# A change to a kernel

A Trainium2 kernel in Tile for eight cores. Each change is traced through the code before it is run; then its result is given, and at the end why.

## The inputs

From the reference program:

~~~python
D_MODEL = 1024
BATCH = 1
SEQ = 1024
DEPTH = 1
CHUNK = 64
N_META = 16
EPS = 1e-6
ATT_HEADS = 8
ATT_KV_HEADS = 2
ATT_HEAD_DIM = 64
WINDOW = 128
WINDOW_CHUNKS = WINDOW // CHUNK
GLA_HEADS = 4
GLA_DK = 64
GLA_DV = 128
GLA_GATE_RANK = 16
GLA_GATE_TEMP = 16.0
D_FF = 2816
ATT_Q = ATT_HEADS * ATT_HEAD_DIM
ATT_KV = ATT_KV_HEADS * ATT_HEAD_DIM
GLA_QK = GLA_HEADS * GLA_DK
GLA_V = GLA_HEADS * GLA_DV
SPLITS = (ATT_Q, ATT_KV, ATT_KV, GLA_QK, GLA_QK, GLA_V, GLA_V, GLA_GATE_RANK, D_MODEL, D_MODEL)
D_IN = ATT_Q + 2 * ATT_KV + 2 * GLA_QK + 2 * GLA_V + GLA_GATE_RANK + 2 * D_MODEL
kernel_name = "hybrid_swa_sink_alibi_gla_macaron_meta"
_drawn_inputs = setup_float32
def setup_float32(seed: int = 0) -> dict:
    key = jax.random.key(0)
    ks = jax.random.split(key, 24)
    f32 = jnp.float32
    def nrm(k, shape, scale):
        return jax.random.normal(k, shape, f32) * scale
    def gain(k, shape):
        return 1.0 + 0.02 * jax.random.normal(k, shape, f32)
    return {
        "x": nrm(ks[0], (BATCH, SEQ, D_MODEL), 1.0),
        "meta_tokens": nrm(ks[1], (N_META, D_MODEL), 1.0),
        "ffn1_norm": gain(ks[2], (DEPTH, D_MODEL)),
        "ffn1_w_gate": nrm(ks[3], (DEPTH, D_MODEL, D_FF), D_MODEL ** -0.5),
        "ffn1_w_up": nrm(ks[4], (DEPTH, D_MODEL, D_FF), D_MODEL ** -0.5),
        "ffn1_w_down": nrm(ks[5], (DEPTH, D_FF, D_MODEL), D_FF ** -0.5),
        "mix_norm": gain(ks[6], (DEPTH, D_MODEL)),
        "w_in": nrm(ks[7], (DEPTH, D_MODEL, D_IN), D_MODEL ** -0.5),
        "gla_gate_w": nrm(ks[8], (DEPTH, GLA_GATE_RANK, GLA_QK), GLA_GATE_RANK ** -0.5),
        "gla_gate_b": nrm(ks[9], (DEPTH, GLA_QK), 0.1),
        "gla_out_norm": gain(ks[10], (DEPTH, GLA_DV)),
        "att_sinks": nrm(ks[11], (DEPTH, ATT_HEADS), 1.0),
        "w_branch_att": nrm(ks[12], (DEPTH, ATT_Q, D_MODEL), ATT_Q ** -0.5),
        "w_branch_gla": nrm(ks[13], (DEPTH, GLA_V, D_MODEL), GLA_V ** -0.5),
        "w_out": nrm(ks[14], (DEPTH, D_MODEL, D_MODEL), D_MODEL ** -0.5),
        "ffn2_norm": gain(ks[15], (DEPTH, D_MODEL)),
        "ffn2_w_gate": nrm(ks[16], (DEPTH, D_MODEL, D_FF), D_MODEL ** -0.5),
        "ffn2_w_up": nrm(ks[17], (DEPTH, D_MODEL, D_FF), D_MODEL ** -0.5),
        "ffn2_w_down": nrm(ks[18], (DEPTH, D_FF, D_MODEL), D_FF ** -0.5),
        "final_norm": gain(ks[19], (D_MODEL,)),
    }
def setup_float32(seed=0):
    import zlib
    import numpy as np
    out = dict(_drawn_inputs(seed))
    spreads = {}
    factors = {'ffn1_norm': 5.711,
     'mix_norm': 4.098,
     'gla_gate_b': 3.993,
     'gla_out_norm': 8.0,
     'att_sinks': 64.0,
     'ffn2_norm': 20.742,
     'final_norm': 8.045}
    for name, (base, spread) in spreads.items():
        noise = np.random.default_rng([zlib.crc32(name.encode()), seed]).standard_normal(out[name].shape)
        drawn = base * np.exp(spread * noise) if base else spread * noise
        out[name] = __import__('jax').numpy.asarray(drawn.astype(out[name].dtype))
    for name, factor in factors.items():
        out[name] = (out[name] * factor).astype(out[name].dtype)
    return out
def setup_inputs():
    return {k: jnp.asarray(v).astype(jnp.bfloat16) for k, v in setup_float32(0).items()}
~~~

## The kernel

This version passes the check below. Parts that the changes do not touch are left out, as marked.

~~~python
import numpy as np
from concourse import bass, mybir
from concourse.libnrt import (
    PhysicalAddress,
    get_dma_mask_from_physical,
    logical_to_physical_core_id,
)
F32 = mybir.dt.float32
BF16 = mybir.dt.bfloat16
AF = mybir.ActivationFunctionType
ALU = mybir.AluOpType
ET = mybir.EngineType
# ... lines 13 to 30 left out
def _mask_between(arm, src, dst):
    base = arm.logical - arm.logical % 8
    s = logical_to_physical_core_id(base + src, arm.node_id_4, trn_type="TRN2")
    d = logical_to_physical_core_id(base + dst, arm.node_id_4, trn_type="TRN2")
    return get_dma_mask_from_physical(s, d)
def _bits(mask):
    return bin(mask).count("1")
def kernel(tc, ins, outs):
    nc = tc.nc
    out = outs[0]
    PE, ACT, DVE, POOL, SP = nc.tensor, nc.scalar, nc.vector, nc.gpsimd, nc.sync
    q = np.arange(128)[:, None]
    kk = np.arange(256)[None, :]
    dist = np.zeros((128, 272), np.float32)
    dist[:, :256] = np.abs(q + 128 - kk)
    mask = np.zeros((128, 272), np.float32)
    mask[:, :256] = np.where(((q < 64) & (kk >= 192)) | ((q >= 64) & (kk < 64)), NEG, 0.0)
# ... lines 48 to 54 stand in the diff
    rk = np.zeros((8, 128, 24), np.float32)
    for r in range(8):
        rk[r, :, 0] = NEG if r == 0 else 0.0
        rk[r, :, 1:8] = (np.arange(7) < r).astype(np.float32)[None, :]
        rk[r, :, 8:24] = (np.arange(16) % 8 != 0).astype(np.float32)[None, :]
    rk_d = nc.inline_tensor(rk, name="k_rk")
    pool_w = tc.sbuf_pool(name="wts", bufs=1)
    pool_a = tc.sbuf_pool(name="act", bufs=1)
    pool_p = tc.psum_pool(name="ps", bufs=1)
    with pool_w as W, pool_a as A, pool_p as P, tc.manual_schedule():
        def sb(shape, dt, tag, bufs=1):
            return A.tile(shape, dt, tag=tag, name=tag, bufs=bufs)
        def ps():
            return P.tile([128, 512], F32, tag="mm", name="mm", bufs=6)
        def pt():
            return P.tile([128, 8, 128], BF16, tag="tr", name="tr", bufs=2)
        bulk = []
        def after(inst, other):
            tc.add_manual_dep(
                inst, other.name,
                mybir.DependencyInfo(mybir.DependencyClass.Sync, mybir.DependencyReason.DATA), reason="pace the weight stream",
            )
        marks = {}
        def wload(dst, src, depth=DEPTH):
            d = SP.dma_start(out=dst, in_=src)
            if len(bulk) >= depth:
                after(d.ins, bulk[-depth])
            bulk.append(d.ins)
        x = ins["x"]
# ... lines 84 to 86 left out
        def wview(n):
            return tuple(ins[f"ffn{n}_w_{w}"][0].rearrange("(k p) n -> p k n", p=128) for w in ("gate", "up", "down"))
        g_d, u_d, d_d = wview(1)
        xin = sb([128, 2, 1024], BF16, "t4")
# ... lines 91 to 97 stand in the diff
        SP.dma_start(out=wg[:, :, 0:256], in_=g_d[:, :, 0:256])
        pid_s = SP.partition_id()
# ... lines 100 to 112 stand in the diff
        wis = [wt([128, 8, b - a], "wi%d" % i, "wi%d" % i) for i, (a, b) in enumerate(sect)]
        def wi(k, c0, c1):
            for t, (a, b) in zip(wis, sect):
                if a <= c0 and c1 <= b:
                    return t[:, k, c0 - a : c1 - a]
            raise ValueError((c0, c1))
        for a, b in ((256, 512), (512, 768), (768, 1024), (1024, 1408)):
            wload(wg[:, :, a:b], g_d[:, :, a:b])
            wload(wu[:, :, a:b], u_d[:, :, a:b])
        for a, b in ((0, 3), (3, 6), (6, 9), (9, 11)):
            wload(wd[:, a:b, :], d_d[:, a:b, :])
# ... lines 124 to 131 stand in the diff
        SP.dma_start(out=goutt[:], in_=ins["gla_out_norm"][0].partition_broadcast(128))
        gft = sb([128, 1024], BF16, "gft")
        wi_d = ins["w_in"][0].rearrange("(k p) n -> p k n", p=128)
        for i, (t, (a, b)) in enumerate(zip(wis, sect)):
            marks["wi%d" % i] = len(bulk)
# ... lines 137 to 141 left out
        wo = mo[:, 0:8192].rearrange("p (k n) -> p k n", k=8)
        wba = mb[:, 0:4096].rearrange("p (k n) -> p k n", k=4)
# ... lines 144 to 146 left out
        gts = extra(mo, 0, 16)
        att = extra(mo, 2048, 4)
        ya = extra(mo, 2560, 4)
        pT = extra(mb, 0, 16).rearrange("p (s h) n -> p s h n", s=2)
# ... lines 151 to 163 stand in the diff
        w2 = []
        for tag, f0, nf in (("wi1", 0, 3), ("wi2", 3, 2), ("wi3", 5, 2), ("wi4", 7, 4)):
            t = wt([128, 8, 2, nf * 128], tag, "w2_%d" % f0)
            for i, w_ in enumerate((g_d2, u_d2)):
# ... lines 168 to 172 left out
        marks["wd2"] = len(bulk)
        for a, b in ((0, 3), (3, 6), (6, 9), (9, 11)):
            wload(wd2[:, a:b, :], d_d2[:, a:b, :])
        SP.dma_start(out=gft[:], in_=ins["final_norm"][:].partition_broadcast(128))
        rcv1 = sb([128, 8, 144], BF16, "rcv1")
        kvp = sb([128, 256], BF16, "kvp")
        mine = sb([128, 260], BF16, "mine")
        every = sb([128, 8, 260], BF16, "every")
        xg2 = sb([128, 2, 8, 128], BF16, "xg2")
# ... lines 182 to 187 left out
        with cc_guard as cc:
            sem = list(cc.sems)
            def pair_send(pieces):
                for arm in tc.SwitchCoreId([ET.Pool], n=256):
                    me = arm.logical % 8
                    pa, mask_ = _target(arm, me ^ 1)
                    for dst, src, s in pieces:
                        cc.remote_dma(dst, src, remote_sem=s, pid=pa.pnc, routing_id=pa.rid, dma_engine_mask=mask_)
                for dst, src, s in pieces:
                    cc.wait_inc(s, 16, acquire=[dst])
            def ring_send(dst, src, s):
                for arm in tc.SwitchCoreId([ET.Pool], n=256):
                    me = arm.logical % 8
                    pa, mask_ = _target(arm, (me + 1) % 8)
                    cc.remote_dma(dst, src, remote_sem=s, pid=pa.pnc, routing_id=pa.rid, dma_engine_mask=mask_)
                    cc.wait_inc(s, _bits(_mask_between(arm, (me + 7) % 8, me)), acquire=[dst])
            ones_b = sb([128, 128], BF16, "ones_b")
            POOL.memset(ones_b[:], 1.0)
            mhalf = sb([128, 16], F32, "mhalf")
            POOL.memset(mhalf[:], -0.5)
            eps1 = sb([128, 1], F32, "eps1")
            POOL.memset(eps1[:], EPS)
            ss = sb([128, 3], F32, "ss")
            DVE.memset(ss[:], 1.0)
            def powrs(dst, src, n, width):
                t = sb(list(src.shape), F32, "powt", bufs=2)
                POOL.tensor_scalar(out=t[:], in0=src, scalar1=1.0 / n, scalar2=EPS, op0=ALU.mult, op1=ALU.add)
# ... lines 215 to 221 stand in the diff
                PE.matmul(dst, ones_f[0:n, :], dg[0:n, 0:n], start=True, stop=True)
            junk = sb([128, 1024], BF16, "u")
            rst = sb([128, 3], F32, "rst")
            xg = sb([128, 8, 272], BF16, "t3")
            h1 = sb([128, 8, 144], F32, "h1")
            def bc(col, n):
                return col.unsqueeze(2).to_broadcast([128, 4, n])
            px = [pt(), pt()]
            pxm = P.tile([128, 8, 128], BF16, tag="mm", name="pxm", bufs=6)
            ptv = P.tile([128, 8, 128], BF16, tag="mm", name="ptv", bufs=6)
            for t in range(2):
# ... lines 233 to 240 stand in the diff
            for k in range(8):
                PE.transpose(pxm[:, k, 0:16], metai[:, k * 128 : (k + 1) * 128], ident[0:16, 0:16])
            for a in (0, 4):
                DVE.tensor_tensor(out=xg[:, a : a + 4, 256:272], in0=pxm[:, a : a + 4, 0:16], in1=bc(gcol[:, a : a + 4], 16), op=ALU.mult)
            ACT.activation(out=junk[0:16], in_=metai[:], func=AF.Square, accum_out=ss[0:16, 2:3])
            powrs(rst[:], ss[:], 1024, 3)
            ACT.activation(out=h1[:, :, 0:128], in_=px[0][:], func=AF.Copy)
            ACT.activation(out=h1[:, :, 128:144], in_=pxm[:, :, 0:16], func=AF.Copy)
            hT = sb([128, 11, 272], BF16, "hT")
            def ffn_mm(p, wgu, i, f, rhs_of, c0, c1):
                for k in range(8):
                    PE.matmul(p[:, c0:c1], wgu(i, k, f), rhs_of(k), start=(k == 0), stop=(k == 7))
            def ffn_act(pg, pu, n, r, hdst):
                tg = sb([128, 272], F32, "sc", bufs=3)
                DVE.tensor_tensor(out=tg[:, 0:n], in0=pg[:, 0:n], in1=r, op=ALU.mult)
                sg = sb([128, 272], BF16, "sg", bufs=2)
                ACT.activation(out=sg[:, 0:n], in_=tg[:, 0:n], func=AF.Silu)
                su = sb([128, 272], BF16, "su", bufs=2)
# ... lines 259 to 262 left out
            for f in range(11):
                pg, pu = ps(), ps()
# ... lines 265 to 269 left out
                if f == 1:
                    p_ = P.tile([128, 512], F32, tag="tr", name="trf", bufs=2)
# ... lines 272 to 274 left out
                    rb1 = sb([128, 272], F32, "kcat")
                    DVE.tensor_copy(out=rb1[:], in_=p_[:, 0:272])
                    ffn_act(*first[0], 272, rb1[:], hT[:, 0, :])
                ffn_act(pg, pu, 272, rb1[:], hT[:, f, :])
            sbd = sb([128, 2, 2, 256], BF16, "t9")
            POOL.memset(sbd[:], 0.0)
            bias = sb([128, 8, 272], BF16, "t4")
# ... lines 282 to 289 stand in the diff
                for f in range(11):
                    PE.matmul(p_[:, 0:144], wd[:, f, m * 128 : (m + 1) * 128], hT[:, f, 128:272], start=(f == 0), stop=(f == 10))
                gate_i = ACT.activation(out=snd1[:, m, :], in_=p_[:, 0:144], func=AF.Copy)
                DVE.tensor_tensor(out=h1[:, m, 128:144], in0=p_[:, 128:144], in1=h1[:, m, 128:144], op=ALU.add)
                DVE.scalar_tensor_tensor(out=bias[:, m, :], in0=dist_t, scalar=-(2.0 ** -(m + 1)), in1=msk[:], op0=ALU.mult, op1=ALU.add)
# ... lines 295 to 297 left out
            after(bulk[marks["wi3"]], gate_i.ins)
            u = sb([128, 8, 144], BF16, "u")
            sq = sb([128, 8, 144], BF16, "sq")
            for a in (0, 4):
                POOL.tensor_tensor(out=h1[:, a : a + 4, :], in0=h1[:, a : a + 4, :], in1=rcv1[:, a : a + 4, :], op=ALU.add)
            for m in range(8):
                p_ = ps()
                for f in range(11):
                    PE.matmul(p_[:, 0:128], wd[:, f, m * 128 : (m + 1) * 128], hT[:, f, 0:128], start=(f == 0), stop=(f == 10))
                DVE.tensor_tensor(out=h1[:, m, 0:128], in0=p_[:, 0:128], in1=h1[:, m, 0:128], op=ALU.add)
# ... lines 308 to 310 left out
            def pst():
                return P.tile([128, 512], F32, tag="tr", name="trf", bufs=2)
# ... lines 313 to 335 left out
            def proj_fm(dst, cols, n0, n1):
                for k in range(8):
                    PE.matmul(dst, cols(k), u[:, k, n0:n1], start=(k == 0), stop=(k == 7))
            def proj_tm(dst, c0, c1, t0, t1):
                for k in range(8):
                    PE.matmul(dst, u[:, k, t0:t1], wi(k, c0, c1), start=(k == 0), stop=(k == 7))
            def wcols(c0, c1):
                return lambda k: wi(k, c0, c1)
            pga = ps()
            proj_fm(pga[0:16, 0:144], wcols(2304, 2320), 0, 144)
            pk = ps()
            proj_fm(pk[:, 0:144], wcols(512, 640), 0, 144)
            p_ss = sumsq(sq, 144)
            c1 = rstd_cols(p_ss, 144)
            for b in range(2):
                proj_fm(pk[:, 144 + b * 144 : 288 + b * 144], wcols(1024 + b * 128, 1152 + b * 128), 0, 144)
            proj_tm(pga[:, 144:272], 640, 768, 0, 128)
            p_ = rstd_rows(c1, 144)
            rb = sb([128, 144], F32, "rb")
            DVE.tensor_copy(out=rb[:], in_=p_[:, 0:144])
# ... lines 356 to 388 stand in the diff
                        out=kcat[t * 64 : t * 64 + 64, g, 128:272], in0=pk[g * 64 : g * 64 + 64, 0:144],
                        in1=rb[g * 64 : g * 64 + 64, :], op=ALU.mult,
# ... lines 391 to 401 stand in the diff
            enb = sb([128, 2, 144], F32, "az")
            ed = sb([128, 2, 144], F32, "ed")
            cb4 = cb[:, :, 0:128].rearrange("p b (c n) -> p b c n", c=2)
# ... lines 405 to 437 stand in the diff
            for b in range(2):
# ... lines 439 to 474 stand in the diff
                    gate_i = DVE.scalar_tensor_tensor(
                        out=mine[rows, b * 128 : 128 + b * 128], in0=kv0[rows, b, :], scalar=eb[rows, b, 127:128],
                        in1=pk1[rows, b * 256 + h * 128 : b * 256 + (h + 1) * 128], op0=ALU.mult, op1=ALU.add,
# ... lines 478 to 501 stand in the diff
                    c0 = 2320 + (q4 * 4 + i) * 128
                    proj_fm(p_[:, i * 128 : (i + 1) * 128], wcols(c0, c0 + 128), 0, 128)
                return p_
            def gates_out(q4, p_):
# ... lines 506 to 547 stand in the diff
            wgt = sb([128, 2, 8], F32, "wgt")
            POOL.memset(ball[:], 0.0)
            ebv = every[:, 0:7, 256:260].rearrange("p j c -> p c j")
            wmask = rkt[:, 1:8].unsqueeze(1).to_broadcast([128, 2, 7])
            DVE.tensor_tensor(out=ball[:, :, 1:8], in0=ebv[:, 0:2], in1=ebv[:, 2:4], op=ALU.add)
            DVE.tensor_tensor(out=ball[:, :, 1:8], in0=ball[:, :, 1:8], in1=wmask, op=ALU.mult)
            DVE.tensor_tensor_scan(
                out=pref[:].rearrange("p b j -> p (b j)"), data0=rkt[:, 8:24], data1=ball[:].rearrange("p b j -> p (b j)"),
                initial=0.0, op0=ALU.mult, op1=ALU.add,
# ... lines 557 to 562 stand in the diff
            for j in range(7):
                for b in range(2):
                    DVE.scalar_tensor_tensor(
                        out=S[:, b, :], in0=every[:, j, b * 128 : (b + 1) * 128], scalar=wgt[:, b, j + 1 : j + 2], in1=S[:, b, :],
                        op0=ALU.mult, op1=ALU.add,
                    )
            for h in range(2):
                rows = slice(h * 64, h * 64 + 64)
                cols = slice(h * 128, h * 128 + 128)
                ACT.activation(out=sbd[rows, 0, :, cols], in_=S[rows, :, :], func=AF.Copy)
                for b in range(2):
                    DVE.scalar_tensor_tensor(
# ... lines 575 to 596 stand in the diff
            for b in range(2):
                p_ = ps()
                for c in range(2):
                    PE.matmul(p_[c * 64 : (c + 1) * 64, 0:256], qe[:, b, c * 64 : (c + 1) * 64], sbd[:, c, b, :], start=True, stop=False, skip_group_check=True)
                for hh in range(2):
                    h = 2 * b + hh
                    PE.matmul(p_[:, hh * 128 : (hh + 1) * 128], att[:, h, :], gv[:, h * 128 : (h + 1) * 128], start=False, stop=(hh == 1), skip_group_check=True)
                for hh in range(2):
                    junk2 = sb([128, 128], BF16, "su", bufs=2)
# ... lines 606 to 650 stand in the diff
            wf2 = lambda i, k, f: w2[f][0][:, k, i, w2[f][1] * 128 : (w2[f][1] + 1) * 128]
            own = lambda k: xg2[:, 0, k, :]
            par_ = lambda k: xg2[:, 1, k, :]
            both = lambda k: xg2[:, :, k, :]
            first = []
            for f in range(3):
                pg, pu = ps(), ps()
                ffn_mm(pg, wf2, 0, f, own, 0, 128)
                ffn_mm(pu, wf2, 1, f, own, 0, 128)
                first.append((pg, pu))
                if f == 0:
                    c2 = rstd_cols(sumsq(sq2, 128), 128)
                if f == 1:
                    p_ = rstd_rows(c2, 128)
# ... lines 665 to 678 stand in the diff
                if f < 3:
                    pg, pu = first[f]
                    ffn_mm(pg, wf2, 0, f, par_, 128, 256)
                    ffn_mm(pu, wf2, 1, f, par_, 128, 256)
                else:
                    pg, pu = ps(), ps()
# ... lines 685 to 687 left out
            snd2 = sb([128, 2, 512], BF16, "t10")
            for n in range(2):
                p_ = ps()
                for f in range(11):
                    PE.matmul(p_[:], hT2[:, f, 128:256], wd2[:, f, n * 512 : (n + 1) * 512], start=(f == 0), stop=(f == 10))
                ACT.activation(out=snd2[:, n, :], in_=p_[:], func=AF.Copy)
            pair_send([(rcv2[:, n, :], snd2[:, n, :], sem[n]) for n in range(2)])
            y = sb([128, 2, 512], F32, "t3")
            yg = sb([128, 2, 512], F32, "t4")
# ... lines 697 to 706 left out
                junk3 = sb([128, 512], BF16, "t2")
# ... lines 708 to 731 left out
~~~

## The check

Each version is built for the chip and then run in the instruction-level simulator with its race detector on. The run must end, and the outputs must be finite and agree with the reference within bounds. A version can fail by a data race, a semaphore race, a deadlock, NaN or inf, wrong values, a read of memory that it has not written, or a refusal by the build. The simulator fills memory that was never written with NaN and refuses most reads of bytes that still belong to an earlier tile. Tile gives a tile its slot at its first write; tiles of one tag take their slots in the order in which the code first writes them, while other ready work may be reordered; a deadlock over slots is found when the kernel is built.

## Change 1, to the kernel above

~~~diff
--- before.py
+++ after.py
@@ -48,7 +48,8 @@
     caus = ((q <= np.arange(128)[None, :]) & (q // 64 == np.arange(128)[None, :] // 64)).astype(np.float32)
     reset = np.ones((128, 2, 144), np.float32)
     reset[:, :, [0, 64, 128]] = 0.0
-    cst = np.concatenate([dist, mask, caus, reset.reshape(128, 288)], axis=1)
+    blk = (q // 16 == np.arange(8)[None, :]).astype(np.float32)
+    cst = np.concatenate([dist, mask, caus, reset.reshape(128, 288), blk], axis=1)
     import ml_dtypes
     cst_d = nc.inline_tensor(cst.astype(ml_dtypes.bfloat16), name="k_cst")
     id_d = nc.inline_tensor(np.eye(128).astype(ml_dtypes.bfloat16), name="k_id")
@@ -91,7 +92,7 @@
         metai = sb([16, 1024], BF16, "t8")
         identt = sb([128, 128], BF16, "ident")
         ident = identt[:]
-        rowsv = sb([26, 128], BF16, "rowsv")
+        rowsv = sb([24, 128], BF16, "rowsv")
         pid_a = ACT.partition_id()
         ACT.dma_start(out=xin[:, 1, :], in_=x[0, bass.ds(((pid_a + 1) % 2) * 128, 128), :])
         SP.dma_start(out=identt[:], in_=id_d[:, :])
@@ -100,13 +101,14 @@
         SP.dma_start(out=xin[:, 0, :], in_=x[0, bass.ds((pid_s % 2) * 128, 128), :])
         SP.dma_start(out=wu[:, :, 0:256], in_=u_d[:, :, 0:256])
         POOL.dma_start(out=metai[:], in_=ins["meta_tokens"][:, :])
-        for i, (nm, a, b) in enumerate((("ffn1_norm", 0, 8), ("mix_norm", 8, 16), ("ffn2_norm", 16, 24), ("gla_gate_b", 24, 26))):
+        for i, (nm, a, b) in enumerate((("ffn1_norm", 0, 8), ("mix_norm", 8, 16), ("ffn2_norm", 16, 24))):
             POOL.dma_start(out=rowsv[a:b, :], in_=ins[nm][0].rearrange("(k p) -> k p", p=128))
-        cstt = sb([128, 960], BF16, "cst")
+        cstt = sb([128, 968], BF16, "cst")
         dist_t = cstt[:, 0:272]
         mask_t = cstt[:, 272:544]
         caus_t = cstt[:, 544:672]
         reset_t = cstt[:, 672:960]
+        blk_t = cstt[:, 960:968]
         def wt(shape, tag, name):
             return W.tile(shape, BF16, tag=tag, name=name)
         sect = ((1792, 2320), (512, 1280), (1280, 1792), (0, 512), (2320, 3344), (3344, 4368))
@@ -124,8 +126,9 @@
         rkt = sb([128, 24], F32, "rkt")
         SP.dma_start(out=rkt[:], in_=rk_d[bass.ds(pid_s, 1), :, :].rearrange("o p f -> (o p) f"))
         SP.dma_start(out=cstt[:], in_=cst_d[:, :])
-        gatew = sb([16, 256], BF16, "gatew")
-        SP.dma_start(out=gatew[:], in_=ins["gla_gate_w"][0])
+        gatew = sb([17, 256], BF16, "gatew")
+        SP.dma_start(out=gatew[0:16, :], in_=ins["gla_gate_w"][0])
+        SP.dma_start(out=gatew[16:17, :], in_=ins["gla_gate_b"][:, :])
         sinkt = sb([128, 8], BF16, "sinkt")
         SP.dma_start(out=sinkt[:], in_=ins["att_sinks"][0].partition_broadcast(128))
         goutt = sb([128, 128], BF16, "goutt")
@@ -151,13 +154,13 @@
         yb = extra(mb, 2048, 4)
         og = extra(mb, 2560, 4)
         wba_d = ins["w_branch_att"][0].rearrange("(g j p) n -> g p j n", g=2, j=4)
+        marks["wb"] = len(bulk)
         wload(wba[0:64], wba_d[0])
         wload(wba[64:128], wba_d[1])
         wbg_d = ins["w_branch_gla"][0].rearrange("(k p) n -> p k n", p=128)
         wo_d = ins["w_out"][0].rearrange("(k p) n -> p k n", p=128)
         for a in (0, 2):
             wload(wbg[:, a : a + 2], wbg_d[:, a : a + 2])
-        marks["wo"] = len(bulk)
         for a in (0, 2, 4, 6):
             wload(wo[:, a : a + 2], wo_d[:, a : a + 2])
         g_d2, u_d2, d_d2 = wview(2)
@@ -215,7 +218,7 @@
                 POOL.tensor_tensor(out=dst, in0=t[:], in1=mhalf[0 : src.shape[0], 0:width], op=ALU.pow)
             ones_f = sb([128, 128], F32, "ones_f")
             POOL.memset(ones_f[:], 1.0)
-            gcol = sb([128, 26], F32, "gcol")
+            gcol = sb([128, 24], F32, "gcol")
             def bcast(dst, col, n):
                 dg = sb([128, 128], F32, "diag", bufs=2)
                 DVE.tensor_scalar(out=dg[0:n, 0:n], in0=ident[0:n, 0:n], scalar1=col, scalar2=None, op0=ALU.mult)
@@ -233,8 +236,8 @@
                 for k in range(8):
                     PE.transpose(px[t][:, k, :], xin[:, t, k * 128 : (k + 1) * 128], ident)
                 if t == 0:
-                    PE.transpose(ptv[:, 0, 0:26], rowsv[:], ident[0:26, 0:26])
-                    DVE.tensor_copy(out=gcol[:], in_=ptv[:, 0, 0:26])
+                    PE.transpose(ptv[:, 0, 0:24], rowsv[:], ident[0:24, 0:24])
+                    DVE.tensor_copy(out=gcol[:], in_=ptv[:, 0, 0:24])
                 for a in (0, 4):
                     DVE.tensor_tensor(out=xg[:, a : a + 4, t * 128 : (t + 1) * 128], in0=px[t][:, a : a + 4], in1=bc(gcol[:, a : a + 4], 128), op=ALU.mult)
                 ACT.activation(out=junk[:], in_=xin[:, t, :], func=AF.Square, accum_out=ss[:, t : t + 1])
@@ -282,8 +285,12 @@
             msk = sb([128, 272], BF16, "msk")
             POOL.tensor_copy(out=msk[:], in_=mask_t)
             POOL.tensor_scalar(out=msk[:, 0:128], in0=mask_t[:, 0:128], scalar1=rkt[:, 0:1], scalar2=None, op0=ALU.add)
-            sinkf = sb([128, 8], F32, "sinkf")
-            POOL.tensor_copy(out=sinkf[:], in_=sinkt[:])
+            nsink = sb([128, 8], F32, "nsink")
+            POOL.tensor_scalar(out=nsink[:], in0=sinkt[:], scalar1=-1.0, scalar2=None, op0=ALU.mult)
+            glow = sb([17, 144], BF16, "glow")
+            POOL.memset(glow[:], 1.0)
+            hgc = sb([128, 8], F32, "hgc")
+            POOL.tensor_scalar(out=hgc[:], in0=gcol[:, 16:24], scalar1=0.5, scalar2=None, op0=ALU.mult)
             snd1 = sb([128, 8, 144], BF16, "t10")
             for m in range(8):
                 p_ = ps()
@@ -356,33 +363,40 @@
             rc, rcm = c1[:, 0:1], c1[0:16, 1:2]
             def rbx(k, n=128):
                 return rb[:, 0:n].unsqueeze(1).to_broadcast([128, k, n])
-            pgv = ps()
-            proj_tm(pgv[:, 0:512], 1280, 1792, 0, 128)
-            paq = ps()
-            proj_fm(paq[:, 0:128], wcols(0, 128), 0, 128)
-            glow = sb([16, 144], BF16, "glow")
-            DVE.tensor_tensor(out=glow[:], in0=pga[0:16, 0:144], in1=rb[0:16, :], op=ALU.mult)
+            paq = [ps(), ps()]
+            def aq_mm(i):
+                for j in range(2):
+                    proj_fm(paq[i][:, j * 128 : j * 128 + 128], wcols(i * 256 + j * 128, i * 256 + j * 128 + 128), 0, 128)
+            aq_mm(0)
+            DVE.tensor_tensor(out=glow[0:16, :], in0=pga[0:16, 0:144], in1=rb[0:16, :], op=ALU.mult)
             kcat = sb([128, 2, 272], BF16, "kcat")
             kvo = sb([128, 256], BF16, "kvo")
             DVE.tensor_tensor(out=kvo[:, 0:128], in0=pk[:, 0:128], in1=rb[:, 0:128], op=ALU.mult)
             ACT.activation(out=kvo[:, 128:256], in_=pga[:, 144:272], func=AF.Copy, scale=rc)
             ring_send(kvp[:], kvo[:], sem[5])
-            proj_fm(paq[:, 128:256], wcols(128, 256), 0, 128)
             pz = ps()
             pzv = pz[:, 0:288].rearrange("p (b n) -> p b n", b=2)
             for b in range(2):
                 PE.matmul(pzv[:, b, :], gatew[:, b * 128 : (b + 1) * 128], glow[:], start=True, stop=True)
-            for j in (2, 3):
-                proj_fm(paq[:, j * 128 : j * 128 + 128], wcols(j * 128, j * 128 + 128), 0, 128)
-            zb = sb([128, 2, 144], F32, "zb")
+            gk = sb([128, 2, 144], BF16, "gk")
+            DVE.tensor_tensor(out=gk[:], in0=pk[:, 144:432].rearrange("p (b n) -> p b n", b=2), in1=rbx(2, 144), op=ALU.mult)
+            aq = sb([128, 4, 128], BF16, "aq")
+            def aq_out(i):
+                DVE.scalar_tensor_tensor(
+                    out=aq[:, 2 * i : 2 * i + 2, :], in0=paq[i][:, 0:256].rearrange("p (a n) -> p a n", a=2), scalar=0.125, in1=rbx(2),
+                    op0=ALU.mult, op1=ALU.mult,
+                )
+            aq_out(0)
+            pgv = ps()
+            proj_tm(pgv[:, 0:512], 1280, 1792, 0, 128)
+            aq_mm(1)
             az = sb([128, 2, 144], F32, "az")
-            for b in range(2):
-                DVE.tensor_scalar(out=zb[:, b, :], in0=pzv[:, b, :], scalar1=gcol[:, 24 + b : 25 + b], scalar2=None, op0=ALU.add)
-            DVE.scalar_tensor_tensor(out=az[:], in0=zb[:], scalar=-1.0, in1=zb[:], op0=ALU.mult, op1=ALU.min)
+            DVE.tensor_scalar(out=az[:], in0=pzv, scalar1=-1.0, scalar2=None, op0=ALU.mult)
+            DVE.tensor_tensor(out=az[:], in0=az[:], in1=pzv, op=ALU.min)
             ACT.activation(out=az[:], in_=az[:], func=AF.Exp)
             ACT.activation(out=az[:], in_=az[:], func=AF.Ln, bias=1.0)
-            gk = sb([128, 2, 144], BF16, "gk")
-            DVE.tensor_tensor(out=gk[:], in0=pk[:, 144:432].rearrange("p (b n) -> p b n", b=2), in1=rbx(2, 144), op=ALU.mult)
+            um = sb([128, 8, 16], BF16, "um")
+            DVE.tensor_tensor(out=um[:], in0=u[:, :, 128:144], in1=rb[:, 128:144].unsqueeze(1).to_broadcast([128, 8, 16]), op=ALU.mult)
             for g in range(2):
                 for t in range(2):
                     DVE.tensor_tensor(
@@ -391,11 +405,15 @@
                     )
             gv = sb([128, 512], BF16, "gv")
             ACT.activation(out=gv[:], in_=pgv[:], func=AF.Copy, scale=rc)
-            la = zb
-            DVE.scalar_tensor_tensor(out=la[:], in0=zb[:], scalar=0.0, in1=az[:], op0=ALU.min, op1=ALU.subtract)
+            pma = ps()
+            for k in range(8):
+                PE.matmul(
+                    pma[:, 0:128], um[:, k, :].unsqueeze(1).to_broadcast([128, 8, 16]), wi(k, 640, 768), start=(k == 0), stop=(k == 7),
+                )
+            DVE.scalar_tensor_tensor(out=az[:], in0=pzv, scalar=0.0, in1=az[:], op0=ALU.min, op1=ALU.subtract)
             cb = sb([128, 2, 144], F32, "cb")
             DVE.tensor_tensor_scan(
-                out=cb[:].rearrange("p b n -> p (b n)"), data0=reset_t, data1=la[:].rearrange("p b n -> p (b n)"),
+                out=cb[:].rearrange("p b n -> p (b n)"), data0=reset_t, data1=az[:].rearrange("p b n -> p (b n)"),
                 initial=0.0, op0=ALU.mult, op1=ALU.add,
             )
             eb = sb([128, 2, 128], F32, "eb")
@@ -405,33 +423,32 @@
             ed4 = ed[:, :, 0:128].rearrange("p b (c n) -> p b c n", c=2)
             DVE.tensor_tensor(out=ed4, in0=cb4[:, :, :, 63:64].to_broadcast([128, 2, 2, 64]), in1=cb4, op=ALU.subtract)
             DVE.tensor_tensor(out=ed[:, :, 128:144], in0=cb[:, :, 143:144].to_broadcast([128, 2, 16]), in1=cb[:, :, 128:144], op=ALU.subtract)
+            ACT.activation(out=ed[:], in_=ed[:], func=AF.Exp, scale=1.0 / 16)
             ACT.activation(out=eb[:], in_=cb[:, :, 0:128], func=AF.Exp, scale=1.0 / 16)
             bsum = sb([128, 2], F32, "bsum")
             DVE.tensor_tensor(out=bsum[:], in0=cb[:, :, 63], in1=cb[:, :, 127], op=ALU.add)
             DVE.tensor_copy(out=mine[:, 256:258], in_=bsum[:])
-            DVE.tensor_tensor(out=mine[:, 258:260], in0=bsum[:], in1=mine[:, 256:258], op=ALU.subtract)
-            ACT.activation(out=ed[:], in_=ed[:], func=AF.Exp, scale=1.0 / 16)
-            aq = sb([128, 4, 128], BF16, "aq")
-            DVE.scalar_tensor_tensor(out=aq[:], in0=paq[:].rearrange("p (a n) -> p a n", a=4), scalar=0.125, in1=rbx(4), op0=ALU.mult, op1=ALU.mult)
             kd = sb([128, 2, 144], BF16, "kd")
             DVE.tensor_tensor(out=kd[:], in0=gk[:], in1=ed[:], op=ALU.mult)
+            DVE.tensor_tensor(out=mine[:, 258:260], in0=bsum[:], in1=mine[:, 256:258], op=ALU.subtract)
+            aq_out(1)
             ACT.activation(out=enb[:, :, 0:128], in_=cb[:, :, 0:128], func=AF.Exp, scale=-1.0 / 16)
+            mavr = sb([128, 128], BF16, "mavr")
+            ACT.activation(out=mavr[:], in_=pma[:, 0:128], func=AF.Copy)
             ACT.preload_act_table_set("exp_and_others")
-            ke = sb([128, 2, 128], BF16, "ke")
-            POOL.tensor_tensor(out=ke[:], in0=gk[:, :, 0:128], in1=enb[:, :, 0:128], op=ALU.mult)
-            qe = sb([128, 2, 128], BF16, "qe")
-            ebr = sb([128, 2, 128], F32, "cb")
-            POOL.tensor_tensor(out=ebr[:], in0=eb[:], in1=rbx(2), op=ALU.mult)
-            pgq = ps()
-            for b in range(2):
-                proj_fm(pgq[:, b * 128 : (b + 1) * 128], wcols(768 + b * 128, 896 + b * 128), 0, 128)
-            pgr = ps()
-            proj_tm(pgr[:, 0:512], 1792, 2304, 0, 128)
             for g in range(2):
                 for t in range(2):
                     POOL.tensor_copy(out=kcat[t * 64 : t * 64 + 64, g, 0:128], in_=kvp[g * 64 : g * 64 + 64, 0:128])
-            mgv = sb([16, 512], BF16, "t2")
-            mav = sb([16, 128], BF16, "mav")
+            ebr = sb([128, 2, 128], F32, "ebr")
+            POOL.tensor_tensor(out=ebr[:], in0=eb[:], in1=rbx(2), op=ALU.mult)
+            ke = sb([128, 2, 128], BF16, "ke")
+            POOL.tensor_tensor(out=ke[:], in0=gk[:, :, 0:128], in1=enb[:, :, 0:128], op=ALU.mult)
+            mavm = sb([128, 8, 64], BF16, "t8")
+            POOL.tensor_tensor(
+                out=mavm[:].rearrange("p (g j) v -> p g j v", g=2),
+                in0=mavr[:].rearrange("p (g v) -> p g v", g=2).unsqueeze(2).to_broadcast([128, 2, 4, 64]),
+                in1=blk_t.rearrange("p (g j) -> p g j", g=2).unsqueeze(3).to_broadcast([128, 2, 4, 64]), op=ALU.mult,
+            )
             p_ = pt()
             for b in range(2):
                 PE.transpose(p_[:, b, :], kd[:, b, 0:128], ident)
@@ -439,36 +456,40 @@
                 PE.transpose(p_[0:16, 2 + b, :], kd[:, b, 128:144], ident)
             kdt = sb([128, 4, 128], BF16, "zb")
             DVE.tensor_copy(out=kdt[:, 0:2, :], in_=p_[:, 0:2, :])
-            DVE.tensor_copy(out=kdt[0:16, 2:4, :], in_=p_[0:16, 2:4, :])
-            DVE.scalar_tensor_tensor(out=qe[:], in0=pgq[:, 0:256].rearrange("p (b n) -> p b n", b=2), scalar=0.125, in1=ebr[:], op0=ALU.mult, op1=ALU.mult)
-            mx = sb([128, 8], F32, "mx")
+            pgq = ps()
+            for b in range(2):
+                proj_fm(pgq[:, b * 128 : (b + 1) * 128], wcols(768 + b * 128, 896 + b * 128), 0, 128)
             nmx = sb([128, 8], F32, "nmx")
             sm_ = sb([128, 8], F32, "sumx")
             esk = sb([128, 8], F32, "esk")
             rsm = sb([128, 8], F32, "rsm")
             pb = sb([128, 8, 272], BF16, "t3")
-            def score(h):
+            def score_mm(h):
                 rows = slice((h % 2) * 64, (h % 2) * 64 + 64)
                 p_ = ps()
                 PE.matmul(p_[:, 0:272], aq[rows, h // 2, :], kcat[rows, h // 4, :], start=True, stop=True)
+                return p_
+            def score_out(h, p_):
                 sc = sb([128, 272], F32, "sc", bufs=3)
                 DVE.tensor_tensor_reduce(
-                    out=sc[:], in0=p_[:, 0:272], in1=bias[:, h, :], scale=1.0, scalar=sinkf[:, h : h + 1],
-                    op0=ALU.add, op1=ALU.max, accum_out=mx[:, h : h + 1],
+                    out=sc[:], in0=p_[:, 0:272], in1=bias[:, h, :], scale=-1.0, scalar=nsink[:, h : h + 1],
+                    op0=ALU.add, op1=ALU.min, accum_out=nmx[:, h : h + 1],
                 )
-                POOL.tensor_scalar(out=nmx[:, h : h + 1], in0=mx[:, h : h + 1], scalar1=-1.0, scalar2=None, op0=ALU.mult)
-                ACT.activation(out=pb[:, h, :], in_=sc[:], func=AF.Exp, bias=nmx[:, h : h + 1], accum_out=sm_[:, h : h + 1])
+                ACT.activation(out=pb[:, h, :], in_=sc[:], func=AF.Exp, scale=-1.0, bias=nmx[:, h : h + 1], accum_out=sm_[:, h : h + 1])
             kv0 = sb([128, 2, 128], F32, "kv0")
             sm = sb([128, 2, 128], F32, "sm")
+            ps0 = score_mm(0)
             pk0, pk1 = ps(), ps()
             for b in range(2):
                 PE.matmul(pk0[:, b * 256 : (b + 1) * 256], kdt[0:64, b, :], gv[0:64, b * 256 : (b + 1) * 256], start=True, stop=True)
                 PE.matmul(pk1[:, b * 256 : (b + 1) * 256], kdt[64:128, b, :], gv[64:128, b * 256 : (b + 1) * 256], start=True, stop=True)
+            ps1 = score_mm(1)
             def diag(p, h):
                 v = p[:, 0:512].rearrange("p (b w) -> p b w", b=2)
                 return v[h * 64 : (h + 1) * 64, :, h * 128 : (h + 1) * 128]
             for h in range(2):
                 ACT.activation(out=kv0[h * 64 : (h + 1) * 64], in_=diag(pk0, h), func=AF.Copy)
+            score_out(0, ps0)
             for b in range(2):
                 for h in range(2):
                     rows = slice(h * 64, (h + 1) * 64)
@@ -478,24 +499,46 @@
                     )
             cc.remote_dma_broadcast_einops(every[:], mine[:], remote_sem=sem[2], repeat="R p f -> S p R f")
             cc.wait_inc(sem[2], 16, acquire=[every[:]])
-            after(bulk[marks["wo"]], gate_i.ins)
+            after(bulk[marks["wb"]], gate_i.ins)
+            qe = sb([128, 2, 128], BF16, "qe")
+            DVE.scalar_tensor_tensor(out=qe[:], in0=pgq[:, 0:256].rearrange("p (b n) -> p b n", b=2), scalar=0.125, in1=ebr[:], op0=ALU.mult, op1=ALU.mult)
+            score_out(1, ps1)
+            DVE.tensor_copy(out=kdt[0:16, 2:4, :], in_=p_[0:16, 2:4, :])
+            score_out(2, score_mm(2))
+            mgv = sb([16, 512], BF16, "t2")
             pmv = ps()
-            proj_tm(pmv[0:16, 0:512], 1280, 1792, 128, 144)
-            ACT.activation(out=mgv[:], in_=pmv[0:16, :], func=AF.Copy, scale=rcm)
+            for k in range(8):
+                PE.matmul(pmv[0:16, :], um[:, k, :], wi(k, 1280, 1792), start=(k == 0), stop=(k == 7))
+            for h in (3, 4, 5):
+                score_out(h, score_mm(h))
+            ACT.activation(out=mgv[:], in_=pmv[0:16, :], func=AF.Copy)
             pkm = ps()
             for b in range(2):
                 PE.matmul(pkm[:, b * 256 : (b + 1) * 256], kdt[0:16, 2 + b, :], mgv[:, b * 256 : (b + 1) * 256], start=True, stop=True)
+            for h in (6, 7):
+                score_out(h, score_mm(h))
             for h in range(2):
                 ACT.activation(out=sm[h * 64 : (h + 1) * 64], in_=diag(pkm, h), func=AF.Copy)
-            for h in range(4):
-                score(h)
             rch = sb([128, 1], F32, "rch")
             POOL.tensor_scalar(out=rch[:], in0=rc, scalar1=0.5, scalar2=None, op0=ALU.mult)
+            DVE.tensor_tensor(out=esk[:], in0=nmx[:], in1=nsink[:], op=ALU.subtract)
+            ACT.activation(out=esk[:], in_=esk[:], func=AF.Exp)
+            DVE.tensor_tensor(out=rsm[:], in0=sm_[:], in1=esk[:], op=ALU.add)
+            DVE.reciprocal(out=rsm[:], in_=rsm[:])
+            for h in range(8):
+                DVE.tensor_scalar(out=pb[:, h, :], in0=pb[:, h, :], scalar1=rsm[:, h : h + 1], scalar2=None, op0=ALU.mult)
+            pgr = ps()
+            proj_tm(pgr[:, 0:512], 1792, 2304, 0, 128)
             sgr = sb([128, 512], BF16, "sgr")
             tgr = sb([128, 512], BF16, "t1")
             ACT.activation(out=tgr[:], in_=pgr[:], func=AF.Tanh, scale=rch[:])
-            for h in range(4, 8):
-                score(h)
+            pat = []
+            for par in range(2):
+                p_ = ps()
+                rows = slice(par * 64, par * 64 + 64)
+                for b in range(2):
+                    PE.matmul(p_[:, b * 128 : (b + 1) * 128], ke[rows, b, :], qe[rows, b, :], start=True, stop=True)
+                pat.append(p_)
             def gates_mm(q4):
                 p_ = ps()
                 for i in range(4):
@@ -506,42 +549,36 @@
                 gz = sb([128, 4, 128], BF16, "sc", bufs=3)
                 DVE.tensor_tensor(out=gz[:], in0=p_[:].rearrange("p (a n) -> p a n", a=4), in1=rbx(4), op=ALU.mult)
                 ACT.activation(out=gts[:, q4 * 4 : q4 * 4 + 4, :], in_=gz[:], func=AF.Tanh, scale=0.5)
-            DVE.tensor_tensor(out=esk[:], in0=sinkf[:], in1=mx[:], op=ALU.subtract)
-            ACT.activation(out=esk[:], in_=esk[:], func=AF.Exp)
-            DVE.tensor_tensor(out=rsm[:], in0=sm_[:], in1=esk[:], op=ALU.add)
-            DVE.reciprocal(out=rsm[:], in_=rsm[:])
-            for h in range(8):
-                DVE.tensor_scalar(out=pb[:, h, :], in0=pb[:, h, :], scalar1=rsm[:, h : h + 1], scalar2=None, op0=ALU.mult)
-            pg0 = gates_mm(0)
-            pat = []
-            for par in range(2):
-                p_ = ps()
-                rows = slice(par * 64, par * 64 + 64)
-                for b in range(2):
-                    PE.matmul(p_[:, b * 128 : (b + 1) * 128], ke[rows, b, :], qe[rows, b, :], start=True, stop=True)
-                pat.append(p_)
-            pma = ps()
-            proj_tm(pma[0:16, 0:128], 640, 768, 128, 144)
-            ACT.activation(out=mav[:], in_=pma[0:16, 0:128], func=AF.Copy, scale=rcm)
-            DVE.scalar_tensor_tensor(out=sgr[:], in0=tgr[:], scalar=1.0, in1=pgr[:], op0=ALU.add, op1=ALU.mult)
             for par in range(2):
                 DVE.tensor_tensor(
                     out=att.rearrange("p (b t) n -> p t b n", t=2)[:, par], in0=pat[par][:, 0:256].rearrange("p (b n) -> p b n", b=2),
                     in1=caus_t.unsqueeze(1).to_broadcast([128, 2, 128]), op=ALU.mult,
                 )
+            DVE.scalar_tensor_tensor(out=sgr[:], in0=tgr[:], scalar=1.0, in1=pgr[:], op0=ALU.add, op1=ALU.mult)
+            pg0 = gates_mm(0)
             gates_out(0, pg0)
+            pTm = sb([128, 128], BF16, "pTm")
+            pTp = [pt(), pt()]
+            pmt = P.tile([128, 8, 128], BF16, tag="mm", name="pmt", bufs=6)
+            for s in range(2):
+                for h in range(8):
+                    PE.transpose(pTp[s][:, h, :], pb[:, h, s * 128 : (s + 1) * 128], ident)
+            mc = sb([128, 8, 16], BF16, "um")
+            POOL.tensor_copy(out=mc[:], in_=pb[:, :, 256:272])
+            PE.transpose(pmt[:, 0, :], mc[:].rearrange("p h m -> p (h m)"), ident)
+            ACT.activation(out=pT[:, 0], in_=pTp[0][:], func=AF.Copy)
+            DVE.tensor_copy(out=pT[:, 1], in_=pTp[1][:])
+            ACT.activation(out=pTm[:], in_=pmt[:, 0, :], func=AF.Copy)
+            po = ps()
+            for g in range(2):
+                hs = slice(4 * g, 4 * g + 4)
+                o_ = po[g * 64 : g * 64 + 64, :]
+                PE.matmul(o_, kvp[:, 128 + g * 64 : 192 + g * 64], pT[:, 0, hs, :].rearrange("p h n -> p (h n)"), start=True, stop=False, skip_group_check=True)
+                PE.matmul(o_, kvo[:, 128 + g * 64 : 192 + g * 64], pT[:, 1, hs, :].rearrange("p h n -> p (h n)"), start=False, stop=False, skip_group_check=True)
+                for j in range(4):
+                    PE.matmul(o_[:, j * 128 : (j + 1) * 128], mavm[:, g * 4 + j, :], pTm[:], start=False, stop=(j == 3), skip_group_check=True)
+            ACT.activation(out=ya.rearrange("p j n -> p (j n)"), in_=po[:], func=AF.Copy)
             pg1 = gates_mm(1)
-            pTm = sb([16, 8, 128], BF16, "t8")
-            ppt = []
-            for s in range(2):
-                p_ = pt()
-                for h in range(8):
-                    PE.transpose(p_[:, h, :], pb[:, h, s * 128 : (s + 1) * 128], ident)
-                ACT.activation(out=pT[:, s], in_=p_[:], func=AF.Copy)
-            p_ = pt()
-            for h in range(8):
-                PE.transpose(p_[0:16, h, :], pb[:, h, 256:272], ident)
-            ACT.activation(out=pTm[:], in_=p_[0:16], func=AF.Copy)
             S = sm
             ball = sb([128, 2, 8], F32, "ball")
             pref = sb([128, 2, 8], F32, "pref")
@@ -557,6 +594,7 @@
             )
             DVE.tensor_tensor(out=wgt[:], in0=pref[:, :, 7:8].to_broadcast([128, 2, 8]), in1=pref[:], op=ALU.subtract)
             ACT.activation(out=wgt[:], in_=wgt[:], func=AF.Exp, scale=1.0 / 16)
+            gates_out(1, pg1)
             DVE.tensor_tensor(out=wgt[:, :, 1:8], in0=wgt[:, :, 1:8], in1=wmask, op=ALU.mult)
             for b in range(2):
                 DVE.tensor_scalar(out=S[:, b, :], in0=S[:, b, :], scalar1=wgt[:, b, 0:1], scalar2=None, op0=ALU.mult)
@@ -575,22 +613,24 @@
                         out=sbd[rows, 1, b, cols], in0=S[rows, b, :], scalar=eb[rows, b, 63:64], in1=kv0[rows, b, :],
                         op0=ALU.mult, op1=ALU.add,
                     )
-            gates_out(1, pg1)
-            pg2 = gates_mm(2)
-            po = ps()
-            for g in range(2):
-                vc = slice(g * 64, g * 64 + 64)
-                hs = slice(4 * g, 4 * g + 4)
-                o_ = po[g * 64 : g * 64 + 64, :]
-                PE.matmul(o_, kvp[:, 128 + g * 64 : 192 + g * 64], pT[:, 0, hs, :].rearrange("p h n -> p (h n)"), start=True, stop=False)
-                PE.matmul(o_, kvo[:, 128 + g * 64 : 192 + g * 64], pT[:, 1, hs, :].rearrange("p h n -> p (h n)"), start=False, stop=False)
-                PE.matmul(o_, mav[:, vc], pTm[:, hs, :].rearrange("p h n -> p (h n)"), start=False, stop=True)
-            ACT.activation(out=ya.rearrange("p j n -> p (j n)"), in_=po[:], func=AF.Copy)
+            h1g = sb([128, 8, 128], F32, "t4")
+            POOL.tensor_tensor(out=h1g[:], in0=h1[:, :, 0:128], in1=gcol[:, 16:24].unsqueeze(2).to_broadcast([128, 8, 128]), op=ALU.mult)
+            mixed = sb([128, 8, 128], BF16, "t10")
+            def branch(w, y, half, g0, dst):
+                p_ = ps()
+                for i in range(4):
+                    m = half * 4 + i
+                    for k in range(4):
+                        PE.matmul(p_[:, i * 128 : (i + 1) * 128], w[:, k, m * 128 : (m + 1) * 128], y[:, k, :], start=(k == 0), stop=(k == 3))
+                g_ = gts[:, g0 + half * 4 : g0 + half * 4 + 4, :].rearrange("p a n -> p (a n)")
+                DVE.scalar_tensor_tensor(out=dst, in0=g_, scalar=1.0, in1=p_[:], op0=ALU.add, op1=ALU.mult)
+            bra = [sb([128, 512], BF16, "bra0"), sb([128, 512], BF16, "bra1")]
+            branch(wba, ya, 0, 0, bra[0][:])
+            branch(wba, ya, 1, 0, bra[1][:])
             DVE.scalar_tensor_tensor(
                 out=sgr[:].rearrange("p (h v) -> p h v", h=4), in0=sgr[:].rearrange("p (h v) -> p h v", h=4), scalar=rch[:],
                 in1=goutt[:].unsqueeze(1).to_broadcast([128, 4, 128]), op0=ALU.mult, op1=ALU.mult,
             )
-            gates_out(2, pg2)
             gss = sb([128, 4], F32, "gss")
             grs = sb([128, 4], F32, "grs")
             pos = []
@@ -606,45 +646,40 @@
                     ACT.activation(out=junk2[:], in_=p_[:, hh * 128 : (hh + 1) * 128], func=AF.Square, accum_out=gss[:, 2 * b + hh : 2 * b + hh + 1])
                 pos.append(p_)
             powrs(grs[:], gss[:], 128, 4)
-            mixed = sb([128, 8, 128], BF16, "t10")
-            def branch(w, y, half, g0, dst):
-                p_ = ps()
-                for i in range(4):
-                    m = half * 4 + i
-                    for k in range(4):
-                        PE.matmul(p_[:, i * 128 : (i + 1) * 128], w[:, k, m * 128 : (m + 1) * 128], y[:, k, :], start=(k == 0), stop=(k == 3))
-                g_ = gts[:, g0 + half * 4 : g0 + half * 4 + 4, :].rearrange("p a n -> p (a n)")
-                DVE.scalar_tensor_tensor(out=dst, in0=g_, scalar=1.0, in1=p_[:], op0=ALU.add, op1=ALU.mult)
-            bra = [sb([128, 512], BF16, "kcat"), sb([128, 512], BF16, "az")]
-            for half in range(2):
-                branch(wba, ya, half, 0, bra[half][:])
-            pg3 = gates_mm(3)
-            gates_out(3, pg3)
+            pg2 = gates_mm(2)
+            gates_out(2, pg2)
             for h in range(4):
                 DVE.scalar_tensor_tensor(
                     out=og[:, h, :], in0=pos[h // 2][:, (h % 2) * 128 : (h % 2 + 1) * 128], scalar=grs[:, h : h + 1],
                     in1=sgr[:, h * 128 : (h + 1) * 128], op0=ALU.mult, op1=ALU.mult,
                 )
+            pg3 = gates_mm(3)
             p_ = pt()
             for h in range(4):
                 PE.transpose(p_[:, h, :], og[:, h, :], ident)
             DVE.tensor_copy(out=yb, in_=p_[:, 0:4, :])
+            gates_out(3, pg3)
             for half in range(2):
                 t2 = sb([128, 512], BF16, "t2")
                 branch(wbg, yb, half, 8, t2[:])
                 DVE.tensor_tensor(out=mixed[:, half * 4 : half * 4 + 4, :].rearrange("p a n -> p (a n)"), in0=bra[half][:], in1=t2[:], op=ALU.add)
-            h2 = sb([128, 8, 128], F32, "t4")
             h2b = sb([128, 8, 128], BF16, "t8")
             sq2 = sb([128, 8, 144], BF16, "sq")
             for half in range(2):
+                pw = [ps() for i in range(4)]
+                def wo_mm(i, ks):
+                    m = half * 4 + i
+                    for k in ks:
+                        PE.matmul(pw[i][:, 0:128], wo[:, k, m * 128 : (m + 1) * 128], mixed[:, k, :], start=(k == 0), stop=(k == 7))
+                if half == 0:
+                    for i in range(4):
+                        wo_mm(i, range(4))
                 for i in range(4):
-                    p_ = ps()
                     m = half * 4 + i
-                    for k in range(8):
-                        PE.matmul(p_[:, 0:128], wo[:, k, m * 128 : (m + 1) * 128], mixed[:, k, :], start=(k == 0), stop=(k == 7))
-                    DVE.scalar_tensor_tensor(out=h2[:, m, :], in0=p_[:, 0:128], scalar=0.5, in1=h1[:, m, 0:128], op0=ALU.mult, op1=ALU.add)
-                    DVE.tensor_scalar(out=xg2[:, 0, m, :], in0=h2[:, m, :], scalar1=gcol[:, 16 + m : 17 + m], scalar2=None, op0=ALU.mult)
-                    ACT.activation(out=sq2[:, m, 0:128], in_=h2[:, m, :], func=AF.Square)
+                    wo_mm(i, range(4, 8) if half == 0 else range(8))
+                    DVE.scalar_tensor_tensor(out=xg2[:, 0, m, :], in0=pw[i][:, 0:128], scalar=hgc[:, m : m + 1], in1=h1g[:, m, :], op0=ALU.mult, op1=ALU.add)
+                    DVE.scalar_tensor_tensor(out=h2b[:, m, :], in0=pw[i][:, 0:128], scalar=0.5, in1=h1[:, m, 0:128], op0=ALU.mult, op1=ALU.add)
+                    ACT.activation(out=sq2[:, m, 0:128], in_=h2b[:, m, :], func=AF.Square)
                 hs = slice(half * 4, half * 4 + 4)
                 pair_send([(xg2[:, 1, hs, :], xg2[:, 0, hs, :], sem[3 + half])])
             ACT.preload_act_table_set("silu_and_others")
@@ -665,14 +700,12 @@
                     gate_i = DVE.tensor_copy(out=rb2[:, 0, :], in_=p_[:, 0:128])
                     after(bulk[marks["wd2"]], gate_i.ins)
                     pair_send([(rb2[:, 1, :], rb2[:, 0, :], sem[6])])
-            ACT.activation(out=h2b[:], in_=h2[:], func=AF.Copy)
         rcv2 = W.tile([128, 2, 512], BF16, tag="wi0", name="rcv2")
         fin = W.tile([128, 8, 1024], BF16, tag="wi5", name="fin")
         POOL.memset(fin[:, 1:8, :], 0.0)
         fsrc = sb([128, 1024], BF16, "t9")
         with tc.collective(replica_groups=[list(range(8))], shared_outs=[rcv2[:], fin[:]], sems=5) as cc:
             sem = list(cc.sems)
-            ACT.activation(out=h2b[:], in_=h2[:], func=AF.Copy)
             hT2 = sb([128, 11, 256], BF16, "hT")
             rb2v = rb2[:].rearrange("p a n -> p (a n)")
             for f in range(11):
~~~

### Trace

1. The hunks, in order.
   - Constants: `blk` makes `cst` 968 columns wide.
   - Inputs: `rowsv` and `gcol` shrink to 24, and `gatew` and `glow` become 17 rows with the gate bias in row 16.
   - Streaming: `marks["wb"]` replaces `marks["wo"]`.
   - Sinks and gains: `nsink` replaces `sinkf`, `mx` goes, and `hgc` is new.
   - Projections: `paq` splits in two, `zb` goes (`az` is reused in place), and `um` and `pma` come early.
   - Tags: `ebr` moves from `cb` to its own tag, `bra` from `kcat`/`az` to `bra0`/`bra1`, and `pTm` from `t8` to its own tag. `mavr` and `um` are new, and `mavm` takes `t8`.
   - Order: scores, gates, `po` and branches are reordered.
   - Tail: `h1g` takes `t4`, `h2` goes, and `wo` is split in k.

2. Constants: 272+272+128+288+8 = 968, which matches `cstt` and `blk_t = cstt[:, 960:968]`. `rowsv` is filled by three DMAs of 8 rows, and `ident[0:24, 0:24]` matches it.

3. Gate bias: does row 16 of `glow` hold ones? `POOL.memset(glow[:], 1.0)` writes all 17 rows, then DVE writes 0:16. Row 16 of `gatew` comes from its own DMA. With K=17 the bias index is b*128+p, as `gcol[:, 24+b]` was. `az` becomes min(-z, z), then exp, ln, then min(z,0)-az. Each DVE instruction has only one PSUM input (`pzv`), as the Trainium skill's PSUM page requires.

4. Score sign: `scale=-1.0` with `min` gives -max when the reduction takes the scaled output. `exp(-sc+nmx)` and `esk = nmx - nsink` agree with that. The scale-before-reduce reading is not printed, so a small doubt remains.

5. Meta values: `um` carries `rb`, so dropping `rcm` is consistent. `pma` rows are 8 copies of 16 tokens, and `mc` is laid out `(h m)`. `mavm` keeps row h*16+m only for head g*4+j (first head rows 0..15, head 4 rows 64..79, last 112..127). In `po` each g starts all 512 columns on partitions g*64..g*64+63, then adds by 128-column blocks. The first_mm clears cover different quadrants, so g=1 leaves g=0 intact.

6. PSUM tag `mm`, six slots, in first-write order:
   - `pga, pk, paq0, pz, pgv, paq1` fill six.
   - `pma` comes six after `pga` (read by `glow` and `kvo`), `pgq` six after `pk`, `ps0` after `paq0`, `pk0` after `pz`, `pk1` after `pgv`, `ps1` after `paq1`.
   - Score 2 comes six after `pma` (read by `mavr`), and `pmv` six after `pgq` (read by `qe`).
   - Scores 3, 4, 5 come six after `ps0, pk0, pk1`; `pkm` six after `ps1`; 6 and 7 six after score 2 and `pmv`.
   - Then `pgr, pat0, pat1, pg0, pmt, po` follow readers already issued.
   - At the end, four `pw` tiles plus the two `wbg` results make six.

   No reader stands behind the writer that waits for it.

7. Does `after(bulk[marks["wb"]], gate_i.ins)` form a cycle? SP holds back `wba` until `mine` is complete. `mine` needs `wi` loads, which are earlier on SP; `wbg`, `wo`, `w2`, `wd2` and `gft` come later and feed nothing before `mine`. POOL's copies into `kcat` do not wait for `sem[2]`, so score 0, which stands ahead of `mine` on DVE, closes no cycle with it. No cycle shows.

8. Slots: `enb` takes `az` after the scan reads it; `mc` takes `um` after `pmv`; `h1g` takes `t4` after score 7 reads `bias`; `h2b` takes `t8` after `po` reads `mavm`. The late `kdt[0:16, 2:4]` copy still reads the kd transpose `p_`, because the score functions use a local name. In each reuse the last reader stands before the new writer and does not wait for it.

9. Space. Tags were split apart, so the total is worth forming. Pool W:
   - `wg`, `wu`, `wd`: 22528 each, 67584. `mo` and `mb` need 8192+3072 = 11264 elements, exactly one such tile, so take them as shared.
   - `wi0`..`wi5`: 4368 columns × 16 = 69888.
   - W is at least 137472 bytes.

10. Pool A, bytes per partition, printed tags only, padded to 32:
    - t4 4352, t8 2048, ident 256, rowsv 256, cst 1952, rkt 96, gatew 512, sinkt 32, goutt 256, gft 2048: 11808.
    - rcv1 2304, kvp 512, mine 544, every 4160, xg2 4096: 23424.
    - ones_b 256, mhalf 64, eps1 and ss 64, powt 64, ones_f 512, gcol 96, diag 1024: 25504.
    - u 2304, rst 32, t3 4352, h1 4608, hT 5984: 42784.
    - sc 3264, sg 1088, su 1088, kcat 1088, t9 2048, msk 544: 51904.
    - nsink 32, glow 288, hgc 32, t10 2304, sq 2304, rb 576, kvo 512: 57952.
    - gk 576, aq 1024, az 1152, um 256, gv 1024, cb 1152, eb 1024, ed 1152, bsum 32, kd 576: 65920.
    - mavr 256, ebr 1024, ke 512, zb 1024, four small 128, kv0 and sm 2048, qe 512: 71424.
    - t2 1024, rch 32, sgr 1024, t1 1024, pTm 256, ball/pref/wgt 192, bra0 and bra1 2048, gss and grs 64: 77088.

    Pools A and W: at least 214560, before `rb2` and other left-out tiles.

11. The limit: the Trainium skill's SBUF page gives 224 KiB active less 16 KiB of descriptor scratch, about 208 KiB, or 212992 bytes. Is that contradicted by the version that passes? Its total is smaller by ebr 1024, bra 2048, um 256, mavr 256, pTm 256, hgc 32 and cst 32, and larger by zb 128, mx 32 and mav 256. The net is 3488 less, so 211072 for the printed tags. Adding about 1024 for `rb2` gives about 212100, still under 212992. The old version therefore fits and the new one is over by at least 1568 bytes, or about 2600 with `rb2`. Unpadded sizes save far less than that.

12. Weighing: data flow, slot order and the weight gate trace clean. The `tensor_tensor_reduce` scale and the broadcast stationary operand of `pma` are minor doubts. The space sum comes first, since allocation happens at build on every schedule. The doubt left is whether the builder's limit is exactly 208 KiB. The forecast is a refusal for lack of SBUF.

Verdict before the run: the build refuses it (chance of passing: 35 in 100).

### Result

The version was refused by the build.

~~~text
AssertionError: matmul: the stationary operand (lhsT) lowers to [[128, 128], [0, 8], [1, 16]], which must be a [K, M] pattern with exactly one free dimension (got 3 dims including the partition dim); slice or rearrange lhsT so its free dims merge (the compiler back end: "RHS AP can only have one free dimension")
~~~

## Trying a fix

The message refuses a matmul whose stationary operand is `[[128, 128], [0, 8], [1, 16]]`: 128 partitions at a row step of 128 elements, eight repeats at step 0, then 16 meta tokens. That row is `um`, 8*16 elements, so the call is `pma`, where the change passes `um[:, k, :].unsqueeze(1).to_broadcast([128, 8, 16])` as lhsT. Steps 0 and 1 cannot merge into one free dimension. Step 12 had it only as a minor doubt. A repair that keeps this matmul must supply 128 real columns per k, in order `(h m)`. A copy `umr` does so and keeps all eight row blocks `mavm` masks; `um` stays for `pmv`. Its tag `t8` is printed as idle between `metai` and `mavm`. The other stationary operands the change adds to `PE.matmul` calls, `um[:, k, :]` and `mavm[:, g * 4 + j, :]`, have one free dimension.

~~~diff
--- before.py
+++ after.py
@@ -398,4 +398,6 @@
             um = sb([128, 8, 16], BF16, "um")
             DVE.tensor_tensor(out=um[:], in0=u[:, :, 128:144], in1=rb[:, 128:144].unsqueeze(1).to_broadcast([128, 8, 16]), op=ALU.mult)
+            umr = sb([128, 8, 128], BF16, "t8")
+            POOL.tensor_copy(out=umr[:].rearrange("p k (h m) -> p k h m", h=8), in_=um[:].unsqueeze(2).to_broadcast([128, 8, 8, 16]))
             for g in range(2):
                 for t in range(2):
@@ -409,5 +411,5 @@
             for k in range(8):
                 PE.matmul(
-                    pma[:, 0:128], um[:, k, :].unsqueeze(1).to_broadcast([128, 8, 16]), wi(k, 640, 768), start=(k == 0), stop=(k == 7),
+                    pma[:, 0:128], umr[:, k, :], wi(k, 640, 768), start=(k == 0), stop=(k == 7),
                 )
             DVE.scalar_tensor_tensor(out=az[:], in0=pzv, scalar=0.0, in1=az[:], op0=ALU.min, op1=ALU.subtract)
~~~

`umr[:, k, :]` is 128 contiguous columns, so the refusal goes. `umr` takes 2048 bytes, the size `metai` and `h2b` already give `t8`, so the space total does not grow. `mavm` waits for the `pma` matmuls, which it needs through `mavr` anyway, so no cycle arises. The main risk is the space excess summed in steps 9 to 11, which this refusal may have hidden; the scale in the score reduction is a smaller one. Chance of passing: 62 in 100.

The patched version was refused by the build.

~~~text
ValueError: Not enough space for pool "act" with 76.46875 kb per partition, max_allocated=0 in MemoryType.SB. There was 73.59375 kb per partition left
Pool allocated at kernel.py:65
~~~

### A second try, on top of the first

The first fault is gone; the space fault it hid now shows. Steps 9 to 11 found it. Pool `act` asks for 76.46875 kb, 78304 bytes, with 73.59375 kb, 75360, left: 2944 over. `bra0`, `bra1` and `ebr` got tags of their own, 3072 bytes in all. A repair must return at least 2944 bytes without reusing a tag whose tile has a reader that waits for the new writer. The older tags fit in the new order. `kcat` is last read by score 7, before `branch(wba, ya, 0, 0, bra[0][:])`. `enb`, in `az`, is last read by `ke`. `cb` is last read by the ACT exponential that writes `enb`, issued before `ebr`. The slots of 1088, 1152 and 1152 bytes hold 1024 each. That brings the pool to 75232 bytes; smaller new tags can stay.

~~~diff
--- before.py
+++ after.py
@@ -442,5 +442,5 @@
                 for t in range(2):
                     POOL.tensor_copy(out=kcat[t * 64 : t * 64 + 64, g, 0:128], in_=kvp[g * 64 : g * 64 + 64, 0:128])
-            ebr = sb([128, 2, 128], F32, "ebr")
+            ebr = sb([128, 2, 128], F32, "cb")
             POOL.tensor_tensor(out=ebr[:], in0=eb[:], in1=rbx(2), op=ALU.mult)
             ke = sb([128, 2, 128], BF16, "ke")
@@ -627,5 +627,5 @@
                 g_ = gts[:, g0 + half * 4 : g0 + half * 4 + 4, :].rearrange("p a n -> p (a n)")
                 DVE.scalar_tensor_tensor(out=dst, in0=g_, scalar=1.0, in1=p_[:], op0=ALU.add, op1=ALU.mult)
-            bra = [sb([128, 512], BF16, "bra0"), sb([128, 512], BF16, "bra1")]
+            bra = [sb([128, 512], BF16, "kcat"), sb([128, 512], BF16, "az")]
             branch(wba, ya, 0, 0, bra[0][:])
             branch(wba, ya, 1, 0, bra[1][:])
~~~

Three tags go, so 3072 bytes return against 2944 missing, with 128 to spare. Each reused slot's last reader is issued before the new writer and does not wait for it, so no slot deadlock should come. What remains is what the build had not reached: the scheduling, the semaphores around the early `wb` gate, the negative scale in the score reduction, and the written-bits in `po`. Those traced clean but have not run. Chance of passing: 72 in 100.

The patched version passed the check.

The pass confirms both cures for the check; the patched version was not run on a chip. The first refusal gave way to a space refusal, so `umr` was tested apart, but the three retaggings only together. Given up are the separate tags of `ebr` and `bra`, whose writes again wait for earlier readers. "Those traced clean" is false of the negative scale: step 4 left a "small doubt", which the pass closes for the simulator.

## Why change 1 failed

A stationary operand may have only one free dimension, by the first message; two dimensions with counts above 1 merge only when the outer step equals the inner step times the inner count, and here the outer step is 0 where 16 is needed. Before the change, `proj_tm` took plain slices of `u`. Without `offset=`, a pool needs, per tag, `bufs` times its largest tile, padded, summed over tags, whatever the schedule. Before it, `ebr` shared the slot of `cb`, and `bra` those of `kcat` and `az`. Both faults stop the build, so no order of events on the engines matters.

On a chip. The build refuses this version, so no program exists and nothing reaches a chip.

The trace in hindsight. Step 12 forecast "a refusal for lack of SBUF". That fault was real, but the first refusal was another one: step 5 checked the row layout of `pma` and not the shape of its lhsT, and step 12 then put that operand among "minor doubts".

The space sum of steps 9 to 11 was borne out by the second run, though it rested on weight tiles taken as shared and on a limit left in doubt. Step 10's 77088 bytes for pool A fall 1216 short of the 78304 asked for, which tiles in left-out lines may explain; `umr` added nothing, since `t8` already held 2048. The W sum of 137472 and the 75360 bytes left make 212832, which is 160 below the 212992 of step 11. Step 11's net of 3488 leaves out `gcol`, which shrank from 128 to 96 padded bytes: the net is 3456.

To carry over. When a change feeds a broadcast or reshaped view to a matmul as lhsT, write out its step and count pairs and check that the free dimensions merge into one; a step of 0 with a count above 1 does not merge with an inner dimension of non-zero step and a count above 1. When it also splits shared tags, sum the pool: a first refusal can hide a second.
